# A change to a kernel

A Trainium2 kernel in Tile for eight cores. Each change is traced through the code before it is run; then its result is given, and at the end why.

## The inputs

From the reference program:

~~~python
D_MODEL = 1024
BATCH = 1
SEQ = 256
DEPTH = 1
N_MIXERS = 2
ATTN_HEADS = 8
HEAD_DIM = D_MODEL // ATTN_HEADS
MOBA_BLOCK = 256
MOBA_TOPK = 3
Q_CHUNK = 16
CONV_WIDTH = 3
FFN_HIDDEN = ((-(-8 * D_MODEL // 3) + 255) // 256) * 256
RMS_EPS = 1e-6
N_ATTN_LAYERS = (DEPTH + N_MIXERS - 1) // N_MIXERS
N_CONV_LAYERS = DEPTH // N_MIXERS
kernel_name = "moba_shortconv_hybrid_trunk"
_drawn_inputs = setup_float32
def setup_float32(seed: int = 0) -> dict:
    key = jax.random.key(0)
    ks = jax.random.split(key, 12)
    D, F = D_MODEL, FFN_HIDDEN
    na, nc = N_ATTN_LAYERS, N_CONV_LAYERS
    f32 = jnp.float32
    def w(k, shape, fan_in):
        return jax.random.normal(k, shape, f32) * (fan_in ** -0.5)
    def gain(k, shape):
        return 1.0 + 0.05 * jax.random.normal(k, shape, f32)
    return {
        "x": jax.random.normal(ks[0], (BATCH, SEQ, D), f32),
        "attn_norm": gain(ks[1], (na, D)),
        "attn_w_qkv": w(ks[2], (na, D, 3 * ATTN_HEADS * HEAD_DIM), D),
        "attn_w_o": w(ks[3], (na, ATTN_HEADS * HEAD_DIM, D), ATTN_HEADS * HEAD_DIM),
        "conv_norm": gain(ks[4], (nc, D)),
        "conv_w_in": w(ks[5], (nc, D, 3 * D), D),
        "conv_w": w(ks[6], (nc, CONV_WIDTH, D), CONV_WIDTH),
        "conv_w_out": w(ks[7], (nc, D, D), D),
        "ffn_norm": gain(ks[8], (DEPTH, D)),
        "ffn_w_in": w(ks[9], (DEPTH, D, 2 * F), D),
        "ffn_w_out": w(ks[10], (DEPTH, F, D), F),
        "final_norm": gain(ks[11], (D,)),
    }
def setup_float32(seed=0):
    import zlib
    import numpy as np
    out = dict(_drawn_inputs(seed))
    spreads = {}
    factors = {'attn_norm': 2.971, 'ffn_norm': 3.823}
    for name, (base, spread) in spreads.items():
        noise = np.random.default_rng([zlib.crc32(name.encode()), seed]).standard_normal(out[name].shape)
        drawn = base * np.exp(spread * noise) if base else spread * noise
        out[name] = __import__('jax').numpy.asarray(drawn.astype(out[name].dtype))
    for name, factor in factors.items():
        out[name] = (out[name] * factor).astype(out[name].dtype)
    return out
def setup_inputs():
    return {k: jnp.asarray(v).astype(jnp.bfloat16) for k, v in setup_float32(0).items()}
~~~

## The kernel

This version passes the check below.

~~~python
import concourse.bass as bass
import concourse.tile as tile
from concourse import mybir
BF = mybir.dt.bfloat16
F32 = mybir.dt.float32
I32 = mybir.dt.int32
AF = mybir.ActivationFunctionType
OP = mybir.AluOpType
AX = mybir.AxisListType
ET = mybir.EngineType
D = 1024
S = 256
NT = 2
FC = 352
FJ = ((slice(0, 256, 2), 128), (slice(1, 256, 2), 128), (slice(256, 352), 96))
EPS = 1e-6
SCALE = 128 ** -0.5
RS = SCALE ** 0.5
NEG = -1e30
MESH = ("core_a", "core_b", "hbm")
def input_shard_spec():
    return {
        "attn_w_o": (None, None, MESH),
        "ffn_w_out": (None, None, MESH),
        "ffn_norm": (None, MESH),
        "final_norm": (MESH,),
    }
def kernel(tc, ins, outs):
    nc = tc.nc
    x = ins["x"]
    out = outs[0]
    pid = nc.sync.partition_id()
    pidT = nc.tensor.partition_id()
    def after(inst, other):
        tc.add_manual_dep(inst.ins, other.ins.name,
                          mybir.DependencyInfo(mybir.DependencyClass.Sync, mybir.DependencyReason.DATA), reason="pace")
    with (
        tc.sbuf_pool(name="w", bufs=1) as wp,
        tc.sbuf_pool(name="tmp", bufs=2) as tp,
        tc.psum_pool(name="ps", bufs=5) as pp,
        tc.psum_pool(name="pt", bufs=2) as pt,
        tc.psum_pool(name="pw", bufs=1) as pw,
        tc.manual_schedule(engines={ET.PE, ET.DVE, ET.Activation, ET.Pool, ET.SP}),
    ):
        def acc_tile():
            return pp.tile([128, 512], F32, name="acc")
        def tps_tile():
            return pt.tile([128, 8, 128], BF, name="tps")
        xs = [wp.tile([128, D], BF, name=f"x{h}") for h in range(NT)]
        gn = wp.tile([8, 128], BF, name="gn")
        gn2 = wp.tile([1, 128], BF, name="gn2")
        nc.sync.dma_start(out=xs[0][:], in_=x[0, 0:128, :])
        nc.sync.dma_start(out=gn[:], in_=ins["attn_norm"][0, :].rearrange("(k p) -> k p", p=128))
        nc.sync.dma_start(out=xs[1][:], in_=x[0, 128:256, :])
        wq = [[wp.tile([128, 4, 128], BF, name=f"wq{t}{c}") for c in range(2)] for t in range(3)]
        wqv = ins["attn_w_qkv"][0, :, :].rearrange("(k p) c -> p k c", p=128)
        for t, c in ((0, 0), (1, 0), (0, 1), (1, 1), (2, 0), (2, 1)):
            nc.sync.dma_start(out=wq[t][c][:], in_=wqv[:, c * 4:c * 4 + 4, bass.ds(pid * 128 + t * D, 128)])
        nc.sync.dma_start(out=gn2[:], in_=ins["ffn_norm"][0:1, :])
        wo = wp.tile([128, 8, 128], BF, name="wo")
        wov = ins["attn_w_o"][0, :, :].rearrange("(k p) c -> p k c", p=128)
        for c in range(2):
            nc.sync.dma_start(out=wo[:, c * 4:c * 4 + 4, :], in_=wov[:, c * 4:c * 4 + 4, :])
        wi = [wp.tile([128, 2, 2, FC], BF, name=f"wi{c}") for c in range(4)]
        wiv = ins["ffn_w_in"][0, :, :].rearrange("(k p) c -> p k c", p=128)
        def load_wi(c, dep=None):
            for t in range(2):
                d = nc.sync.dma_start(out=wi[c][:, :, t, :], in_=wiv[:, c * 2:c * 2 + 2, bass.ds(pid * FC + t * 2816, FC)])
                if dep is not None:
                    after(d, dep)
        load_wi(0)
        load_wi(1)
        gfin = wp.tile([128, 128], BF, name="gfin")
        wx = wp.tile([128, 8, 2, 128], BF, name="wx")
        wx2 = wp.tile([96, 8, 128], BF, name="wx2")
        wxv = ins["ffn_w_out"][0, :, :].rearrange("(r f) c -> f r c", r=8)
        def load_wx(dep):
            for c in range(2):
                after(nc.sync.dma_start(out=wx[:, c * 4:c * 4 + 4, :, :].rearrange("p r i c -> p r (i c)"),
                                        in_=wxv[0:256, c * 4:c * 4 + 4, :].rearrange("(p i) r c -> p r i c", i=2)), dep)
            for c in range(2):
                after(nc.sync.dma_start(out=wx2[:, c * 4:c * 4 + 4, :], in_=wxv[256:352, c * 4:c * 4 + 4, :]), dep)
            after(nc.sync.dma_start(out=gfin[:], in_=ins["final_norm"][:].unsqueeze(0).to_broadcast([128, 128])), dep)
        zer = wp.tile([128, 512], BF, name="zer")
        nc.vector.memset(zer[:], 0.0)
        ones = wp.tile([128, 128], BF, name="ones")
        nc.vector.memset(ones[:], 1.0)
        nhalf = wp.tile([128, 2], F32, name="nhalf")
        nc.vector.memset(nhalf[:], -0.5)
        epst = wp.tile([128, 1], F32, name="epst")
        nc.vector.memset(epst[:], EPS)
        warm = wp.tile([128, 1], F32, name="warm")
        nc.scalar.activation(warm[:], epst[:], AF.Exp)
        ident = wp.tile([128, 128], BF, name="ident")
        nc.gpsimd.memset(ident[:], 1.0)
        nc.gpsimd.affine_select(out=ident[:], in_=ident[:], pattern=[[-1, 128]], compare_op=OP.is_equal, fill=0.0,
                                base=0, channel_multiplier=1)
        mask = wp.tile([128, 128], BF, name="mask")
        nc.gpsimd.memset(mask[:], 0.0)
        nc.gpsimd.affine_select(out=mask[:], in_=mask[:], pattern=[[-1, 128]], compare_op=OP.is_ge, fill=NEG,
                                base=0, channel_multiplier=1)
        identf = wp.tile([128, 128], F32, name="identf")
        nc.gpsimd.tensor_copy(identf[:], ident[:])
        wps = pw.tile([128, 512], F32, name="wps")
        def spin(n, cols=512):
            for _ in range(n):
                nc.tensor.matmul(wps[:, 0:cols], zer[:, 0:128], zer[:, 0:cols], start=True, stop=True)
        spin(5)
        g9 = wp.tile([128, 9], F32, name="g9")
        ss = wp.tile([128, 2], F32, name="ss")
        xT = wp.tile([128, 6, S], BF, name="xT")
        xT2 = wp.tile([128, 2, S], BF, name="xT2")
        def xk(k, sl=slice(0, S)):
            return xT[:, k, sl] if k < 6 else xT2[:, k - 6, sl]
        tx2 = pp.tile([128, 2, 512], BF, name="tx2", tag="acc")
        for h in range(NT):
            tx = tps_tile()
            for k in range(6):
                nc.tensor.transpose(tx[:, k, :], xs[h][:, k * 128:(k + 1) * 128], ident[:])
            if h == 0:
                gps = pp.tile([128, 1024], BF, name="gps", tag="acc")
                nc.tensor.transpose(gps[:, 0:8], gn[:], ident[0:8, 0:8])
                nc.vector.tensor_copy(g9[:, 0:8], gps[:, 0:8])
            for k in range(6, 8):
                nc.tensor.transpose(tx2[:, k - 6, h * 128:(h + 1) * 128], xs[h][:, k * 128:(k + 1) * 128], ident[:])
            junk = tp.tile([128, D], BF, name="junk")
            nc.scalar.activation(junk[:], xs[h][:], AF.Square, accum_out=ss[:, h:h + 1])
            nc.vector.tensor_tensor(xT[:, :, h * 128:(h + 1) * 128], tx[:, 0:6, :],
                                    g9[:, 0:6].unsqueeze(2).to_broadcast([128, 6, 128]), OP.mult)
        for k in range(6, 8):
            nc.scalar.activation(xT2[:, k - 6, :], tx2[:, k - 6, 0:S], AF.Copy, scale=g9[:, k:k + 1])
        var = wp.tile([128, 2], F32, name="var")
        rs = wp.tile([128, 2], F32, name="rs")
        r = wp.tile([128, 2], F32, name="r")
        nc.gpsimd.tensor_scalar(var[:], ss[:], 1.0 / (D * SCALE), EPS / SCALE, OP.mult, OP.add)
        nc.gpsimd.tensor_tensor(rs[:], var[:], nhalf[:], OP.pow)
        nc.gpsimd.tensor_scalar(r[:], rs[:], 1.0 / RS, None, OP.mult)
        qa, ka = acc_tile(), acc_tile()
        rb = wp.tile([128, S], F32, name="rb")
        for c in range(2):
            for t, dst in ((0, qa), (1, ka)):
                for k in range(4):
                    nc.tensor.matmul(dst[:, 0:S], wq[t][c][:, k, :], xk(c * 4 + k), start=c + k == 0, stop=c * 4 + k == 7)
                if c == 1 and t == 0:
                    rps = acc_tile()
                    for h in range(NT):
                        nc.tensor.matmul(rps[:, h * 128:(h + 1) * 128], rs[:, h:h + 1].to_broadcast([128, 128]), identf[:],
                                         start=True, stop=True)
                    nc.scalar.copy(rb[:], rps[:, 0:S])
        q = [wp.tile([128, 128], F32, name=f"q{h}") for h in range(NT)]
        kk = [wp.tile([128, 128], F32, name=f"kk{h}") for h in range(NT)]
        v = wp.tile([128, NT, 128], BF, name="v")
        sps = [acc_tile(), acc_tile()]
        for h in range(NT):
            hs = slice(h * 128, (h + 1) * 128)
            nc.vector.tensor_tensor(q[h][:], qa[:, hs], rb[:, hs], OP.mult)
            nc.vector.tensor_tensor(kk[h][:], ka[:, hs], rb[:, hs], OP.mult)
            nc.tensor.matmul(sps[h][:, hs], ident[:], mask[:], start=True, stop=False)
            nc.tensor.matmul(sps[h][:, hs], q[h][:], kk[h][:], start=False, stop=True)
            if h:
                nc.tensor.matmul(sps[h][:, 0:128], q[1][:], kk[0][:], start=True, stop=True)
        atA = [wp.tile([128, 8, 128], BF, name=f"atA{h}") for h in range(NT)]
        x1A = [wp.tile([128, 8, 128], BF, name=f"x1A{h}") for h in range(NT)]
        stA = [wp.tile([128, 8, 1], F32, name=f"stA{h}") for h in range(NT)]
        acA = [[wp.tile([n, 8, 128], BF, name=f"acA{h}{j}") for j, (_, n) in enumerate(FJ)] for h in range(NT)]
        fiA = [wp.tile([128, 8, 65], I32, name=f"fiA{h}") for h in range(NT)]
        shared = [t[:] for t in (*atA, *x1A, *stA, *acA[0], *acA[1], *fiA)]
        with tc.collective(replica_groups=[list(range(8))], shared_outs=shared, sems=14) as cc:
            sems = list(cc.sems)
            def bcast(dst, src):
                sem = sems.pop()
                inc = cc.remote_dma_broadcast_einops(dst, src, remote_sem=sem, repeat="R p f -> S p R f")
                cc.wait_inc(sem, inc, acquire=[dst])
                return cc.last_trigger
            p = [wp.tile([128, (h + 1) * 128], BF, name=f"p{h}") for h in range(NT)]
            for h in range(NT):
                nk = (h + 1) * 128
                nmx = tp.tile([128, 1], F32, name="nmx")
                nc.vector.tensor_reduce(nmx[:], sps[h][:, 0:nk], axis=AX.X, op=OP.max, negate=True)
                sm = tp.tile([128, 1], F32, name="sm")
                nc.scalar.activation(p[h][:], sps[h][:, 0:nk], AF.Exp, bias=nmx[:], accum_out=sm[:])
                rsm = tp.tile([128, 1], F32, name="rsm")
                nc.vector.reciprocal(rsm[:], sm[:])
                nc.vector.tensor_scalar(p[h][:], p[h][:], rsm[:], None, OP.mult)
            for h in range(NT):
                va = acc_tile()
                for k in range(8):
                    nc.tensor.matmul(va[:, 0:128], xk(k, slice(h * 128, (h + 1) * 128)), wq[2][k // 4][:, k % 4, :],
                                     start=k == 0, stop=k == 7)
                nc.vector.tensor_scalar(v[:, h, :], va[:, 0:128], r[:, h:h + 1], None, OP.mult)
            at = [wp.tile([128, 128], BF, name=f"at{h}") for h in range(NT)]
            for h in range(NT):
                tps = tps_tile()
                for j in range(h + 1):
                    nc.tensor.transpose(tps[:, j, :], p[h][:, j * 128:(j + 1) * 128], ident[:])
                pT = tp.tile([128, 2, 128], BF, name="pT")
                nc.scalar.copy(pT[:, 0:h + 1, :], tps[:, 0:h + 1, :])
                acc = acc_tile()
                for j in range(h + 1):
                    nc.tensor.matmul(acc[:, 0:128], v[:, j, :], pT[:, j, :], start=j == 0, stop=j == h)
                last = nc.vector.tensor_copy(at[h][:], acc[:, 0:128])
                bcast(atA[h][:], at[h][:])
                load_wi(2 + h, last)
            xoT = wp.tile([128, NT, 128], BF, name="xoT")
            xoG = wp.tile([128, NT, 128], F32, name="xoG")
            tps = tps_tile()
            nc.tensor.transpose(tps[:, 2, 0:1], gn2[:], ident[0:1, 0:1])
            for h in range(NT):
                nc.tensor.transpose(tps[:, h, :], xs[h][:, bass.ds(pidT * 128, 128)], ident[:])
            nc.vector.tensor_copy(g9[:, 8:9], tps[:, 2, 0:1])
            nc.vector.tensor_copy(xoT[:], tps[:, 0:2, :])
            nc.vector.tensor_scalar(xoG[:], xoT[:], g9[:, 8:9], None, OP.mult)
            x1b = [None] * NT
            for h in range(NT):
                acc = acc_tile()
                for k in range(8):
                    nc.tensor.matmul(acc[:, 0:128], wo[:, k, :], atA[h][:, k, :], start=k == 0, stop=k == 7)
                xg = wp.tile([128, 128], BF, name=f"xg{h}")
                last = nc.vector.scalar_tensor_tensor(xg[:], acc[:, 0:128], g9[:, 8:9], xoG[:, h, :], OP.mult, OP.add)
                bcast(x1A[h][:], xg[:])
                b = wp.tile([128, 128], BF, name=f"x1b{h}")
                x1b[h] = b
                nc.vector.tensor_tensor(b[:], acc[:, 0:128], xoT[:, h, :], OP.add)
                sq = tp.tile([128, 128], BF, name="sq")
                nc.scalar.activation(sq[:], b[:], AF.Square)
                sacc = acc_tile()
                nc.tensor.matmul(sacc[:, 0:1], sq[:], ones[:, 0:1], start=True, stop=True)
                st = wp.tile([128, 1], F32, name=f"st{h}")
                nc.scalar.copy(st[:], sacc[:, 0:1])
                bcast(stA[h][:], st[:])
            load_wx(last)
            hr = wp.tile([128, 2], F32, name="hr")
            hr2 = wp.tile([128, 2], F32, name="hr2")
            def ffn_norm(h):
                s2 = tp.tile([128, 1], F32, name="s2")
                nc.vector.reduce_sum(s2[:], stA[h][:, :, 0], axis=AX.X)
                v2 = tp.tile([128, 1], F32, name="v2")
                nc.gpsimd.tensor_scalar(v2[:], s2[:], 1.0 / D, EPS, OP.mult, OP.add)
                r2 = tp.tile([128, 1], F32, name="r2")
                nc.gpsimd.tensor_tensor(r2[:], v2[:], nhalf[:, 0:1], OP.pow)
                nc.gpsimd.tensor_scalar(hr[:, h:h + 1], r2[:], 0.5, None, OP.mult)
                nc.gpsimd.tensor_tensor(hr2[:, h:h + 1], hr[:, h:h + 1], r2[:], OP.mult)
            def up(gu, h, j, k):
                sl, n = FJ[j]
                nc.tensor.matmul(gu[:, 0:2 * n].rearrange("p (t n) -> p t n", t=2), x1A[h][:, k, :],
                                 wi[k // 2][:, k % 2, :, sl], start=k == 0, stop=k == 7)
            def glu(gu, h, j):
                n = FJ[j][1]
                t = tp.tile([128, 128], F32, name="t")
                nc.scalar.activation(t[:, 0:n], gu[:, 0:n], AF.Tanh, scale=hr[:, h:h + 1])
                a = tp.tile([128, 128], F32, name="a")
                nc.vector.scalar_tensor_tensor(a[:, 0:n], t[:, 0:n], 1.0, gu[:, 0:n], OP.add, OP.mult)
                b = wp.tile([128, n], BF, name=f"b{h}{j}")
                nc.vector.scalar_tensor_tensor(b[:], a[:, 0:n], hr2[:, h:h + 1], gu[:, n:2 * n], OP.mult, OP.mult)
                return b
            def send(b, h, j):
                n = FJ[j][1]
                tps = tps_tile()
                nc.tensor.transpose(tps[:n, 0, :], b[:], ident[:])
                bT = wp.tile([n, 128], BF, name=f"bT{h}{j}")
                nc.scalar.copy(bT[:], tps[:n, 0, :])
                bcast(acA[h][j][:], bT[:])
            ffn_norm(0)
            ffn_norm(1)
            gus = [acc_tile() for _ in FJ]
            for k in range(8):
                for j in range(3):
                    up(gus[j], 0, j, k)
            bs = [glu(gus[j], 0, j) for j in range(3)]
            prev = None
            for j in range(3):
                gu = acc_tile()
                for k in range(8):
                    up(gu, 1, j, k)
                if j == 0:
                    for jj in range(3):
                        send(bs[jj], 0, jj)
                b = glu(gu, 1, j)
                if prev is not None:
                    send(prev, 1, j - 1)
                prev = b
            send(prev, 1, 2)
            nc.scalar.activation(warm[:], epst[:], AF.Sqrt)
            for h in range(NT):
                acc = acc_tile()
                nc.tensor.matmul(acc[:, 0:128], x1b[h][:], ident[:], start=True, stop=False)
                for j in range(3):
                    for rr in range(8):
                        nc.tensor.matmul(acc[:, 0:128], acA[h][j][:, rr, :], wx[:, rr, j, :] if j < 2 else wx2[:, rr, :],
                                         start=False, stop=j == 2 and rr == 7)
                fi = wp.tile([128, 65], I32, name=f"fi{h}")
                junk2 = tp.tile([128, 128], BF, name="junk2")
                nc.scalar.activation(junk2[:], acc[:, 0:128], AF.Square, accum_out=fi[:, 64:65].bitcast(F32))
                nc.vector.tensor_tensor(fi[:, 0:64].bitcast(BF), acc[:, 0:128], gfin[:], OP.mult)
                bcast(fiA[h][:], fi[:])
            for h in range(NT):
                s3 = tp.tile([128, 1], F32, name="s3")
                nc.vector.reduce_sum(s3[:], fiA[h][:, :, 64:65].bitcast(F32).rearrange("p r o -> p (r o)"), axis=AX.X)
                sd = tp.tile([128, 1], F32, name="sd")
                nc.scalar.activation(sd[:], s3[:], AF.Sqrt, bias=epst[:], scale=1.0 / D)
                r3 = tp.tile([128, 1], F32, name="r3")
                nc.vector.reciprocal(r3[:], sd[:])
                o = tp.tile([128, 8, 128], BF, name="o")
                nc.vector.tensor_scalar(o[:], fiA[h][:, :, 0:64].bitcast(BF), r3[:], None, OP.mult)
                nc.sync.dma_start(out=out[0, h * 128:(h + 1) * 128, :], in_=o[:].rearrange("p r c -> p (r c)"))
~~~

## The check

Each version is built for the chip and then run in the instruction-level simulator with its race detector on. The run must end, and the outputs must be finite and agree with the reference within bounds. A version can fail by a data race, a semaphore race, a deadlock, NaN or inf, wrong values, a read of memory that it has not written, or a refusal by the build. The simulator fills memory that was never written with NaN and refuses most reads of bytes that still belong to an earlier tile. Tile gives a tile its slot at its first write; tiles of one tag take their slots in the order in which the code first writes them, while other ready work may be reordered; a deadlock over slots is found when the kernel is built.

## Change 1, to the kernel above

~~~diff
--- before.py
+++ after.py
@@ -50,8 +50,8 @@
         gn = wp.tile([8, 128], BF, name="gn")
         gn2 = wp.tile([1, 128], BF, name="gn2")
         nc.sync.dma_start(out=xs[0][:], in_=x[0, 0:128, :])
-        nc.sync.dma_start(out=gn[:], in_=ins["attn_norm"][0, :].rearrange("(k p) -> k p", p=128))
-        nc.sync.dma_start(out=xs[1][:], in_=x[0, 128:256, :])
+        nc.scalar.dma_start(out=gn[:], in_=ins["attn_norm"][0, :].rearrange("(k p) -> k p", p=128))
+        nc.scalar.dma_start(out=xs[1][:], in_=x[0, 128:256, :])
         wq = [[wp.tile([128, 4, 128], BF, name=f"wq{t}{c}") for c in range(2)] for t in range(3)]
         wqv = ins["attn_w_qkv"][0, :, :].rearrange("(k p) c -> p k c", p=128)
         for t, c in ((0, 0), (1, 0), (0, 1), (1, 1), (2, 0), (2, 1)):
@@ -101,6 +101,8 @@
                                 base=0, channel_multiplier=1)
         identf = wp.tile([128, 128], F32, name="identf")
         nc.gpsimd.tensor_copy(identf[:], ident[:])
+        identh = wp.tile([128, 128], F32, name="identh")
+        nc.gpsimd.tensor_scalar(identh[:], ident[:], 0.5 * D ** 0.5, None, OP.mult)
         wps = pw.tile([128, 512], F32, name="wps")
         def spin(n, cols=512):
             for _ in range(n):
@@ -112,21 +114,21 @@
         xT2 = wp.tile([128, 2, S], BF, name="xT2")
         def xk(k, sl=slice(0, S)):
             return xT[:, k, sl] if k < 6 else xT2[:, k - 6, sl]
+        gps = pp.tile([128, 1024], BF, name="gps", tag="acc")
+        nc.tensor.transpose(gps[:, 0:8], gn[:], ident[0:8, 0:8])
+        nc.vector.tensor_copy(g9[:, 0:8], gps[:, 0:8])
         tx2 = pp.tile([128, 2, 512], BF, name="tx2", tag="acc")
         for h in range(NT):
             tx = tps_tile()
             for k in range(6):
                 nc.tensor.transpose(tx[:, k, :], xs[h][:, k * 128:(k + 1) * 128], ident[:])
-            if h == 0:
-                gps = pp.tile([128, 1024], BF, name="gps", tag="acc")
-                nc.tensor.transpose(gps[:, 0:8], gn[:], ident[0:8, 0:8])
-                nc.vector.tensor_copy(g9[:, 0:8], gps[:, 0:8])
             for k in range(6, 8):
                 nc.tensor.transpose(tx2[:, k - 6, h * 128:(h + 1) * 128], xs[h][:, k * 128:(k + 1) * 128], ident[:])
             junk = tp.tile([128, D], BF, name="junk")
             nc.scalar.activation(junk[:], xs[h][:], AF.Square, accum_out=ss[:, h:h + 1])
-            nc.vector.tensor_tensor(xT[:, :, h * 128:(h + 1) * 128], tx[:, 0:6, :],
-                                    g9[:, 0:6].unsqueeze(2).to_broadcast([128, 6, 128]), OP.mult)
+            for a, b in ((0, 4), (4, 6)):
+                nc.vector.tensor_tensor(xT[:, a:b, h * 128:(h + 1) * 128], tx[:, a:b, :],
+                                        g9[:, a:b].unsqueeze(2).to_broadcast([128, b - a, 128]), OP.mult)
         for k in range(6, 8):
             nc.scalar.activation(xT2[:, k - 6, :], tx2[:, k - 6, 0:S], AF.Copy, scale=g9[:, k:k + 1])
         var = wp.tile([128, 2], F32, name="var")
@@ -135,37 +137,52 @@
         nc.gpsimd.tensor_scalar(var[:], ss[:], 1.0 / (D * SCALE), EPS / SCALE, OP.mult, OP.add)
         nc.gpsimd.tensor_tensor(rs[:], var[:], nhalf[:], OP.pow)
         nc.gpsimd.tensor_scalar(r[:], rs[:], 1.0 / RS, None, OP.mult)
-        qa, ka = acc_tile(), acc_tile()
+        qk = [acc_tile(), acc_tile()]
         rb = wp.tile([128, S], F32, name="rb")
-        for c in range(2):
-            for t, dst in ((0, qa), (1, ka)):
+        def proj(t, c, h):
+            for k in range(4):
+                nc.tensor.matmul(qk[h][:, t * 128:(t + 1) * 128], wq[t][c][:, k, :], xk(c * 4 + k, slice(h * 128, (h + 1) * 128)),
+                                 start=c + k == 0, stop=c * 4 + k == 7)
+        for h in range(NT):
+            proj(0, 0, h)
+            proj(1, 0, h)
+        proj(0, 1, 0)
+        proj(0, 1, 1)
+        rps = acc_tile()
+        for h in range(NT):
+            nc.tensor.matmul(rps[:, h * 128:(h + 1) * 128], rs[:, h:h + 1].to_broadcast([128, 128]), identf[:],
+                             start=True, stop=True)
+        nc.scalar.copy(rb[:], rps[:, 0:S])
+        proj(1, 1, 0)
+        proj(1, 1, 1)
+        qs = [wp.tile([128, 2, 128], F32, name=f"qs{h}") for h in range(NT)]
+        v = wp.tile([128, NT, 128], BF, name="v")
+        for h in range(NT):
+            nc.vector.tensor_tensor(qs[h][:], qk[h][:, 0:256].rearrange("p (t n) -> p t n", t=2),
+                                    rb[:, h * 128:(h + 1) * 128].unsqueeze(1).to_broadcast([128, 2, 128]), OP.mult)
+        va = [acc_tile(), acc_tile()]
+        def vproj(c):
+            for h in range(NT):
                 for k in range(4):
-                    nc.tensor.matmul(dst[:, 0:S], wq[t][c][:, k, :], xk(c * 4 + k), start=c + k == 0, stop=c * 4 + k == 7)
-                if c == 1 and t == 0:
-                    rps = acc_tile()
-                    for h in range(NT):
-                        nc.tensor.matmul(rps[:, h * 128:(h + 1) * 128], rs[:, h:h + 1].to_broadcast([128, 128]), identf[:],
-                                         start=True, stop=True)
-                    nc.scalar.copy(rb[:], rps[:, 0:S])
-        q = [wp.tile([128, 128], F32, name=f"q{h}") for h in range(NT)]
-        kk = [wp.tile([128, 128], F32, name=f"kk{h}") for h in range(NT)]
-        v = wp.tile([128, NT, 128], BF, name="v")
+                    nc.tensor.matmul(va[h][:, 0:128], xk(c * 4 + k, slice(h * 128, (h + 1) * 128)), wq[2][c][:, k, :],
+                                     start=c + k == 0, stop=c * 4 + k == 7)
+        vproj(0)
         sps = [acc_tile(), acc_tile()]
         for h in range(NT):
             hs = slice(h * 128, (h + 1) * 128)
-            nc.vector.tensor_tensor(q[h][:], qa[:, hs], rb[:, hs], OP.mult)
-            nc.vector.tensor_tensor(kk[h][:], ka[:, hs], rb[:, hs], OP.mult)
             nc.tensor.matmul(sps[h][:, hs], ident[:], mask[:], start=True, stop=False)
-            nc.tensor.matmul(sps[h][:, hs], q[h][:], kk[h][:], start=False, stop=True)
+            nc.tensor.matmul(sps[h][:, hs], qs[h][:, 0, :], qs[h][:, 1, :], start=False, stop=True)
             if h:
-                nc.tensor.matmul(sps[h][:, 0:128], q[1][:], kk[0][:], start=True, stop=True)
+                nc.tensor.matmul(sps[h][:, 0:128], qs[1][:, 0, :], qs[0][:, 1, :], start=True, stop=True)
+        vproj(1)
         atA = [wp.tile([128, 8, 128], BF, name=f"atA{h}") for h in range(NT)]
         x1A = [wp.tile([128, 8, 128], BF, name=f"x1A{h}") for h in range(NT)]
         stA = [wp.tile([128, 8, 1], F32, name=f"stA{h}") for h in range(NT)]
         acA = [[wp.tile([n, 8, 128], BF, name=f"acA{h}{j}") for j, (_, n) in enumerate(FJ)] for h in range(NT)]
-        fiA = [wp.tile([128, 8, 65], I32, name=f"fiA{h}") for h in range(NT)]
-        shared = [t[:] for t in (*atA, *x1A, *stA, *acA[0], *acA[1], *fiA)]
-        with tc.collective(replica_groups=[list(range(8))], shared_outs=shared, sems=14) as cc:
+        fsA = [wp.tile([128, 8, 1], F32, name=f"fsA{h}") for h in range(NT)]
+        fiA = [wp.tile([128, 8, 128], BF, name=f"fiA{h}") for h in range(NT)]
+        shared = [t[:] for t in (*atA, *x1A, *stA, *acA[0], *acA[1], *fsA, *fiA)]
+        with tc.collective(replica_groups=[list(range(8))], shared_outs=shared, sems=16) as cc:
             sems = list(cc.sems)
             def bcast(dst, src):
                 sem = sems.pop()
@@ -173,113 +190,104 @@
                 cc.wait_inc(sem, inc, acquire=[dst])
                 return cc.last_trigger
             p = [wp.tile([128, (h + 1) * 128], BF, name=f"p{h}") for h in range(NT)]
-            for h in range(NT):
-                nk = (h + 1) * 128
-                nmx = tp.tile([128, 1], F32, name="nmx")
-                nc.vector.tensor_reduce(nmx[:], sps[h][:, 0:nk], axis=AX.X, op=OP.max, negate=True)
+            rsm = [wp.tile([128, 1], F32, name=f"rsm{h}") for h in range(NT)]
+            nmx = [wp.tile([128, 1], F32, name=f"nmx{h}") for h in range(NT)]
+            for h in range(NT):
+                nc.vector.tensor_reduce(nmx[h][:], sps[h][:, 0:(h + 1) * 128], axis=AX.X, op=OP.max, negate=True)
+            for h in range(NT):
                 sm = tp.tile([128, 1], F32, name="sm")
-                nc.scalar.activation(p[h][:], sps[h][:, 0:nk], AF.Exp, bias=nmx[:], accum_out=sm[:])
-                rsm = tp.tile([128, 1], F32, name="rsm")
-                nc.vector.reciprocal(rsm[:], sm[:])
-                nc.vector.tensor_scalar(p[h][:], p[h][:], rsm[:], None, OP.mult)
-            for h in range(NT):
-                va = acc_tile()
-                for k in range(8):
-                    nc.tensor.matmul(va[:, 0:128], xk(k, slice(h * 128, (h + 1) * 128)), wq[2][k // 4][:, k % 4, :],
-                                     start=k == 0, stop=k == 7)
-                nc.vector.tensor_scalar(v[:, h, :], va[:, 0:128], r[:, h:h + 1], None, OP.mult)
+                nc.scalar.activation(p[h][:], sps[h][:, 0:(h + 1) * 128], AF.Exp, bias=nmx[h][:], accum_out=sm[:])
+                nc.vector.reciprocal(rsm[h][:], sm[:])
+                if h == 0:
+                    nc.scalar.activation(v[:, 0, :], va[0][:, 0:128], AF.Copy, scale=r[:, 0:1])
+                    nc.vector.tensor_scalar(v[:, 1, :], va[1][:, 0:128], r[:, 1:2], None, OP.mult)
             at = [wp.tile([128, 128], BF, name=f"at{h}") for h in range(NT)]
+            lasts = []
             for h in range(NT):
                 tps = tps_tile()
                 for j in range(h + 1):
                     nc.tensor.transpose(tps[:, j, :], p[h][:, j * 128:(j + 1) * 128], ident[:])
                 pT = tp.tile([128, 2, 128], BF, name="pT")
                 nc.scalar.copy(pT[:, 0:h + 1, :], tps[:, 0:h + 1, :])
+                den = acc_tile()
+                nc.tensor.matmul(den[:, 0:128], rsm[h][:].to_broadcast([128, 128]), identf[:], start=True, stop=True)
+                dn = tp.tile([128, 128], F32, name="dn")
+                nc.scalar.copy(dn[:], den[:, 0:128])
                 acc = acc_tile()
                 for j in range(h + 1):
                     nc.tensor.matmul(acc[:, 0:128], v[:, j, :], pT[:, j, :], start=j == 0, stop=j == h)
-                last = nc.vector.tensor_copy(at[h][:], acc[:, 0:128])
+                lasts.append(nc.vector.tensor_tensor(at[h][:], acc[:, 0:128], dn[:], OP.mult))
                 bcast(atA[h][:], at[h][:])
-                load_wi(2 + h, last)
-            xoT = wp.tile([128, NT, 128], BF, name="xoT")
-            xoG = wp.tile([128, NT, 128], F32, name="xoG")
             tps = tps_tile()
             nc.tensor.transpose(tps[:, 2, 0:1], gn2[:], ident[0:1, 0:1])
-            for h in range(NT):
-                nc.tensor.transpose(tps[:, h, :], xs[h][:, bass.ds(pidT * 128, 128)], ident[:])
             nc.vector.tensor_copy(g9[:, 8:9], tps[:, 2, 0:1])
-            nc.vector.tensor_copy(xoT[:], tps[:, 0:2, :])
-            nc.vector.tensor_scalar(xoG[:], xoT[:], g9[:, 8:9], None, OP.mult)
             x1b = [None] * NT
             for h in range(NT):
                 acc = acc_tile()
+                nc.tensor.matmul(acc[:, 0:128], xs[h][:, bass.ds(pidT * 128, 128)], ident[:], start=True, stop=False)
                 for k in range(8):
-                    nc.tensor.matmul(acc[:, 0:128], wo[:, k, :], atA[h][:, k, :], start=k == 0, stop=k == 7)
+                    nc.tensor.matmul(acc[:, 0:128], wo[:, k, :], atA[h][:, k, :], start=False, stop=k == 7)
                 xg = wp.tile([128, 128], BF, name=f"xg{h}")
-                last = nc.vector.scalar_tensor_tensor(xg[:], acc[:, 0:128], g9[:, 8:9], xoG[:, h, :], OP.mult, OP.add)
+                lasts.append(nc.vector.tensor_scalar(xg[:], acc[:, 0:128], g9[:, 8:9], None, OP.mult))
                 bcast(x1A[h][:], xg[:])
+                sq = tp.tile([128, 128], BF, name="sq")
+                nc.scalar.activation(sq[:], acc[:, 0:128], AF.Square)
                 b = wp.tile([128, 128], BF, name=f"x1b{h}")
                 x1b[h] = b
-                nc.vector.tensor_tensor(b[:], acc[:, 0:128], xoT[:, h, :], OP.add)
-                sq = tp.tile([128, 128], BF, name="sq")
-                nc.scalar.activation(sq[:], b[:], AF.Square)
+                nc.vector.tensor_copy(b[:], acc[:, 0:128])
                 sacc = acc_tile()
                 nc.tensor.matmul(sacc[:, 0:1], sq[:], ones[:, 0:1], start=True, stop=True)
                 st = wp.tile([128, 1], F32, name=f"st{h}")
-                nc.scalar.copy(st[:], sacc[:, 0:1])
+                last = nc.scalar.copy(st[:], sacc[:, 0:1])
                 bcast(stA[h][:], st[:])
+            load_wi(2, lasts[0])
+            load_wi(3, lasts[2])
             load_wx(last)
-            hr = wp.tile([128, 2], F32, name="hr")
-            hr2 = wp.tile([128, 2], F32, name="hr2")
+            rr = [wp.tile([128, 128], F32, name=f"rr{h}") for h in range(NT)]
+            hr = [wp.tile([128, 1], F32, name=f"hr{h}") for h in range(NT)]
             def ffn_norm(h):
                 s2 = tp.tile([128, 1], F32, name="s2")
                 nc.vector.reduce_sum(s2[:], stA[h][:, :, 0], axis=AX.X)
-                v2 = tp.tile([128, 1], F32, name="v2")
-                nc.gpsimd.tensor_scalar(v2[:], s2[:], 1.0 / D, EPS, OP.mult, OP.add)
-                r2 = tp.tile([128, 1], F32, name="r2")
-                nc.gpsimd.tensor_tensor(r2[:], v2[:], nhalf[:, 0:1], OP.pow)
-                nc.gpsimd.tensor_scalar(hr[:, h:h + 1], r2[:], 0.5, None, OP.mult)
-                nc.gpsimd.tensor_tensor(hr2[:, h:h + 1], hr[:, h:h + 1], r2[:], OP.mult)
+                nc.gpsimd.tensor_scalar(hr[h][:], s2[:], D * EPS, -0.5, OP.add, OP.pow)
+            def ffn_norm2(h):
+                rps = acc_tile()
+                nc.tensor.matmul(rps[:, 0:128], hr[h][:].to_broadcast([128, 128]), identh[:], start=True, stop=True)
+                nc.scalar.copy(rr[h][:], rps[:, 0:128])
             def up(gu, h, j, k):
                 sl, n = FJ[j]
-                nc.tensor.matmul(gu[:, 0:2 * n].rearrange("p (t n) -> p t n", t=2), x1A[h][:, k, :],
-                                 wi[k // 2][:, k % 2, :, sl], start=k == 0, stop=k == 7)
+                for t in range(2):
+                    nc.tensor.matmul(gu[0:n, t * 128:(t + 1) * 128], wi[k // 2][:, k % 2, t, sl], x1A[h][:, k, :],
+                                     start=k == 0, stop=k == 7)
             def glu(gu, h, j):
                 n = FJ[j][1]
+                gs = tp.tile([128, 128], F32, name="gs")
+                nc.vector.tensor_tensor(gs[:n], gu[:n, 0:128], rr[h][:n], OP.mult)
                 t = tp.tile([128, 128], F32, name="t")
-                nc.scalar.activation(t[:, 0:n], gu[:, 0:n], AF.Tanh, scale=hr[:, h:h + 1])
-                a = tp.tile([128, 128], F32, name="a")
-                nc.vector.scalar_tensor_tensor(a[:, 0:n], t[:, 0:n], 1.0, gu[:, 0:n], OP.add, OP.mult)
-                b = wp.tile([128, n], BF, name=f"b{h}{j}")
-                nc.vector.scalar_tensor_tensor(b[:], a[:, 0:n], hr2[:, h:h + 1], gu[:, n:2 * n], OP.mult, OP.mult)
-                return b
-            def send(b, h, j):
-                n = FJ[j][1]
-                tps = tps_tile()
-                nc.tensor.transpose(tps[:n, 0, :], b[:], ident[:])
-                bT = wp.tile([n, 128], BF, name=f"bT{h}{j}")
-                nc.scalar.copy(bT[:], tps[:n, 0, :])
-                bcast(acA[h][j][:], bT[:])
+                nc.scalar.activation(t[:n], gs[:n], AF.Tanh)
+                us = tp.tile([128, 128], F32, name="us")
+                nc.vector.tensor_tensor(us[:n], gu[:n, 128:256], rr[h][:n], OP.mult)
+                m = tp.tile([128, 128], F32, name="m")
+                nc.vector.scalar_tensor_tensor(m[:n], gs[:n], 2.0, us[:n], OP.mult, OP.mult)
+                b = wp.tile([n, 128], BF, name=f"b{h}{j}")
+                nc.vector.scalar_tensor_tensor(b[:], t[:n], 1.0, m[:n], OP.add, OP.mult)
+                bcast(acA[h][j][:], b[:])
             ffn_norm(0)
             ffn_norm(1)
             gus = [acc_tile() for _ in FJ]
             for k in range(8):
                 for j in range(3):
                     up(gus[j], 0, j, k)
-            bs = [glu(gus[j], 0, j) for j in range(3)]
-            prev = None
+                if k == 4:
+                    ffn_norm2(0)
+            for j in range(3):
+                glu(gus[j], 0, j)
             for j in range(3):
                 gu = acc_tile()
                 for k in range(8):
                     up(gu, 1, j, k)
                 if j == 0:
-                    for jj in range(3):
-                        send(bs[jj], 0, jj)
-                b = glu(gu, 1, j)
-                if prev is not None:
-                    send(prev, 1, j - 1)
-                prev = b
-            send(prev, 1, 2)
+                    ffn_norm2(1)
+                glu(gu, 1, j)
             nc.scalar.activation(warm[:], epst[:], AF.Sqrt)
             for h in range(NT):
                 acc = acc_tile()
@@ -288,18 +296,23 @@
                     for rr in range(8):
                         nc.tensor.matmul(acc[:, 0:128], acA[h][j][:, rr, :], wx[:, rr, j, :] if j < 2 else wx2[:, rr, :],
                                          start=False, stop=j == 2 and rr == 7)
-                fi = wp.tile([128, 65], I32, name=f"fi{h}")
+                fs = wp.tile([128, 1], F32, name=f"fs{h}")
+                fi = wp.tile([128, 128], BF, name=f"fi{h}")
                 junk2 = tp.tile([128, 128], BF, name="junk2")
-                nc.scalar.activation(junk2[:], acc[:, 0:128], AF.Square, accum_out=fi[:, 64:65].bitcast(F32))
-                nc.vector.tensor_tensor(fi[:, 0:64].bitcast(BF), acc[:, 0:128], gfin[:], OP.mult)
+                nc.scalar.activation(junk2[:], acc[:, 0:128], AF.Square, accum_out=fs[:])
+                bcast(fsA[h][:], fs[:])
+                nc.vector.tensor_tensor(fi[:], acc[:, 0:128], gfin[:], OP.mult)
                 bcast(fiA[h][:], fi[:])
             for h in range(NT):
                 s3 = tp.tile([128, 1], F32, name="s3")
-                nc.vector.reduce_sum(s3[:], fiA[h][:, :, 64:65].bitcast(F32).rearrange("p r o -> p (r o)"), axis=AX.X)
+                nc.vector.reduce_sum(s3[:], fsA[h][:, :, 0], axis=AX.X)
                 sd = tp.tile([128, 1], F32, name="sd")
                 nc.scalar.activation(sd[:], s3[:], AF.Sqrt, bias=epst[:], scale=1.0 / D)
                 r3 = tp.tile([128, 1], F32, name="r3")
                 nc.vector.reciprocal(r3[:], sd[:])
                 o = tp.tile([128, 8, 128], BF, name="o")
-                nc.vector.tensor_scalar(o[:], fiA[h][:, :, 0:64].bitcast(BF), r3[:], None, OP.mult)
-                nc.sync.dma_start(out=out[0, h * 128:(h + 1) * 128, :], in_=o[:].rearrange("p r c -> p (r c)"))
+                for c in range(2):
+                    cs = slice(c * 4, c * 4 + 4)
+                    nc.vector.tensor_scalar(o[:, cs, :], fiA[h][:, cs, :], r3[:], None, OP.mult)
+                    nc.sync.dma_start(out=out[0, h * 128:(h + 1) * 128, c * 512:c * 512 + 512],
+                                      in_=o[:, cs, :].rearrange("p r c -> p (r c)"))
~~~

### Trace

1. Hunks in the diff's order.
 - `gn` and `xs[1]` load from the `nc.scalar` queue.
 - New `identh`, [128,128] F32, written on gpsimd.
 - The `pp.tile` call of `gps` now precedes that of `tx2`; the `xT` multiply is split 0:4 and 4:6.
 - `qa`/`ka` become `qk[0]`/`qk[1]`, one bank per token half, with q in columns 0:128 and k in 128:256. `qs` replaces `q`/`kk`; `va` is split into `vproj(0)` and `vproj(1)`.
 - `fsA` is added, `fiA` becomes BF, sems go from 14 to 16.
 - Softmax division moves behind the value matmul through `den`/`dn`.
 - The residual enters the `wo` accumulation through an identity matmul; `xoT`/`xoG` go. `load_wi(2)` and `load_wi(3)` move later.
 - `ffn_norm` is shortened, with `ffn_norm2` and `rr`; `up` emits the transposed result in two matmuls per k; `glu` is rewritten; `send` is removed.
 - The tail sends `fs` and `fi` separately and stores each half of the output in two pieces.

2. Loads. Can `nc.scalar.dma_start` carry a plain copy? The Trainium skill's DMA page lists ACT as an HWDGE issuer. `gn` and `xs[1]` are whole fresh tiles with no earlier user, and the transposes read them under the same names. Tile supplies the semaphores. Closed.

3. `identh` is `ident` times 0.5*32 = 16, written on gpsimd from SBUF to SBUF after `affine_select` finishes `ident`. Its reader is the matmul in `ffn_norm2`, much later. Closed.

4. Slots of `acc` (5 buffers). First writes run gps 1, tx2 2, qk0 3, qk1 4, rps 5, va0 1, va1 2, then sps0, sps1, den0, acc, den1, acc. Does va1 get slot 2? `tx2` is released by the two `AF.Copy` activations, which precede `xT2` use. Does sps0 get a slot? `rps` is released by the `rb` copy and `qk[0]` by the `qs[0]` multiply, which needs `rb`, whose matmuls stand earlier on PE. The activation writing `v[:, 0, :]`, which releases `va[0]`, follows only Exp on ACT, and Exp needs sps0. The next tiles are wo-acc, sacc, wo-acc, sacc, the three gus, the `ffn_norm2(0)` tile, gu, the `ffn_norm2(1)` tile. The last can take the slot of the `ffn_norm2(0)` tile, freed by the copy into `rr[0]`, earlier on ACT. No cycle.

5. PSUM bits of `qk`. The lines are `nc.tensor.matmul(qk[h][:, t * 128:(t + 1) * 128], ...` with `start=c + k == 0, stop=c * 4 + k == 7`. A tile [128,512] F32 is 2048 bytes per partition, exactly one bank. Both t=0 and t=1 write all four quadrants of that bank. Are two groups open in it at once?
 For h=0: `proj(0, 0, h)` k=0 starts, overwriting columns 0:128 and setting their bits; k=1..3 add, giving q over chunks 0..3. `proj(1, 0, h)` k=0 also has start=True.
 The Trainium skill's PSUM page says such a matmul clears the written-bits of the whole 2 KiB bank over the written quadrants, not merely its own columns, and leaves data alone. So the bits of columns 0:128 are now clear, while 128:256 become set.
 Next for this bank is `proj(0, 1, 0)`, k=0, chunk 4, start = (1+0==0) = False. At columns 0:128 the bit is clear, so the product overwrites the partial sum. k=1..3 then add. Q holds chunks 4..7 only.
 `proj(1, 1, 0)` finds its own bits still set, since nothing started in between, so k is complete. For h=1 in `qk[1]` the sequence is the same.
 Could PE order rescue it? The page states matmuls start and complete in program order, and PE is in the manual schedule. The loss is certain: the group for q lost 512 of its 1024 input features. The value stays finite.

6. Does anything read NaN because of this? Each column is written by a matmul before `qs[h]` reads it. The scores come out finite; the later softmax uses a row maximum. No NaN from here.

7. `sps`: in `sps[1]` the third matmul starts on columns 0:128 after the group in 128:256 has finished, so cleared bits no longer matter there. `va[0]` and `va[1]` are separate banks, each with one group: `vproj(0)` starts once, `vproj(1)` adds. `sps` starts between them in other banks. Closed.

8. Softmax. `rsm[h][:].to_broadcast([128, 128])` as stationary against `identf` gives rsm[n] on every partition; `acc` has value channels on partitions and queries on columns, so `acc * dn` scales by query. Closed by the shapes.

9. Residual. `xs[h][:, bass.ds(pidT * 128, 128)]` against `ident` gives [channel, token] and starts; eight `wo` products follow with start=False in the same columns. No other start enters that bank before stop: `sacc` has its own tile. `xg` is then (x + attention) times gain. Closed.

10. `up`. For each k, t=0 writes `gu[0:n, 0:128]` and t=1 writes `gu[0:n, 128:256]`, both with `start=k == 0`, in one bank. At k=0, t=0 starts; then t=1 starts and clears t=0's bits. At k=1, t=0 has start=False on clear bits and overwrites the k=0 product; k=2..7 add. The gate loses chunk 0 of 8, while the up half keeps all eight. For j=2, n=96 covers three whole quadrants and the effect is the same. The old single matmul with a [p,2,n] output had one start per bank, so this loss is new with the split. It occurs in all six (h, j) tiles.

11. `glu` algebra: `hr` = (s2 + D*EPS)^-0.5 = rstd/32, times 16 gives rr = rstd/2. `gs` = g/2, `us` = u/2, m = 2*gs*us = gu/2, b = (1+tanh(g/2))*gu/2, which is silu(g)*u. Only the gate's sum is wrong. `for rr in range(8)` rebinds the name `rr` after the last `glu` call has been traced, so the shadowing is harmless.

12. Semaphores: atA 2, x1A 2, stA 2, acA 6, fsA 2, fiA 2 add up to 16, matching `sems=16`; each pop is used once. `shared` includes `*fsA`. `load_wi(2, lasts[0])` waits on at[0], `load_wi(3, lasts[2])` on xg[0], `load_wx(last)` on the `st[1]` copy; all are traced earlier, so no cycle forms on SP.

13. Tail: `fs` gets the accumulator, `fi` the gained row, and the stores cover columns c*512 to c*512+512. Writers precede readers. Closed.

14. Size of the error. Q computed from half its features changes all attention scores. Independently, dropping one eighth of the gate's features gives an error near sqrt(1/8), about 35% of a typical gate, in every hidden unit, with `ffn_norm` raised by 3.823 so the feed-forward term is large. Neither can hide within rounding-level bounds.

15. Weighing: no build fault, ordering fault or deadlock was found, and on the chip the written-bit rule raises no error of its own. The q loss in step 5 comes first and holds on every schedule; the gate loss in step 10 is equally certain. The forecast is a run that ends with finite outputs that disagree with the reference.

Verdict before the run: it gives wrong values (chance of passing: 3 in 100).

### Result

The version was refused by the build.

~~~text
AssertionError: tensor_scalar on nc.gpsimd: op0=add and op1=pow must each be one of bypass, add, subtract, mult, max, min, is_equal, is_gt, is_ge, is_le, is_lt, the Pool engine's TENSOR_SCALAR op set (neuron-cc: NCC_IXCG966 "Instruction engine check failed (Pool)"; a bit-vector op pair is a Vector-engine-only form there, NCC_IBIR766). not_equal and the bit-vector ops run on nc.vector.tensor_scalar; divide, pow, mod and abs_max on neither engine's tensor_scalar
~~~

## Trying a fix

The message refuses a gpsimd tensor_scalar with op0=add and op1=pow, since pow is outside that form's listed ops. The change brought it in with `nc.gpsimd.tensor_scalar(hr[h][:], s2[:], D * EPS, -0.5, OP.add, OP.pow)`. Step 11 checked only its algebra. The same message rules pow out of VectorE's tensor_scalar too. A repair can use the add alone, then gpsimd `tensor_tensor` with `nhalf` as exponent, as the passing kernel does for `rs`. No other printed tensor_scalar uses pow. The refusal also hid the written-bit losses of steps 5 and 10: a second start in a shared bank clears an unfinished group's bits. Each q or gate group must finish before its neighbour starts. The order already used in `sps[1]` supplies that and keeps the banks and transposed layout.

~~~diff
--- before.py
+++ after.py
@@ -146,5 +146,4 @@
         for h in range(NT):
             proj(0, 0, h)
-            proj(1, 0, h)
         proj(0, 1, 0)
         proj(0, 1, 1)
@@ -154,6 +153,7 @@
                              start=True, stop=True)
         nc.scalar.copy(rb[:], rps[:, 0:S])
-        proj(1, 1, 0)
-        proj(1, 1, 1)
+        for h in range(NT):
+            proj(1, 0, h)
+            proj(1, 1, h)
         qs = [wp.tile([128, 2, 128], F32, name=f"qs{h}") for h in range(NT)]
         v = wp.tile([128, NT, 128], BF, name="v")
@@ -249,14 +249,15 @@
                 s2 = tp.tile([128, 1], F32, name="s2")
                 nc.vector.reduce_sum(s2[:], stA[h][:, :, 0], axis=AX.X)
-                nc.gpsimd.tensor_scalar(hr[h][:], s2[:], D * EPS, -0.5, OP.add, OP.pow)
+                v2 = tp.tile([128, 1], F32, name="v2")
+                nc.gpsimd.tensor_scalar(v2[:], s2[:], D * EPS, None, OP.add)
+                nc.gpsimd.tensor_tensor(hr[h][:], v2[:], nhalf[:, 0:1], OP.pow)
             def ffn_norm2(h):
                 rps = acc_tile()
                 nc.tensor.matmul(rps[:, 0:128], hr[h][:].to_broadcast([128, 128]), identh[:], start=True, stop=True)
                 nc.scalar.copy(rr[h][:], rps[:, 0:128])
-            def up(gu, h, j, k):
+            def up(gu, h, j, k, t):
                 sl, n = FJ[j]
-                for t in range(2):
-                    nc.tensor.matmul(gu[0:n, t * 128:(t + 1) * 128], wi[k // 2][:, k % 2, t, sl], x1A[h][:, k, :],
-                                     start=k == 0, stop=k == 7)
+                nc.tensor.matmul(gu[0:n, t * 128:(t + 1) * 128], wi[k // 2][:, k % 2, t, sl], x1A[h][:, k, :],
+                                 start=k == 0, stop=k == 7)
             def glu(gu, h, j):
                 n = FJ[j][1]
@@ -275,8 +276,9 @@
             ffn_norm(1)
             gus = [acc_tile() for _ in FJ]
-            for k in range(8):
-                for j in range(3):
-                    up(gus[j], 0, j, k)
-                if k == 4:
+            for t in range(2):
+                for k in range(8):
+                    for j in range(3):
+                        up(gus[j], 0, j, k, t)
+                if t == 0:
                     ffn_norm2(0)
             for j in range(3):
@@ -284,6 +286,7 @@
             for j in range(3):
                 gu = acc_tile()
-                for k in range(8):
-                    up(gu, 1, j, k)
+                for t in range(2):
+                    for k in range(8):
+                        up(gu, 1, j, k, t)
                 if j == 0:
                     ffn_norm2(1)
~~~

The pow now runs in the gpsimd form the passing kernel already builds, and `v2` adds only two small slots. Every shared bank finishes one column group before the next starts, so cleared bits touch finished sums alone. Slot order in `acc` is unchanged. Remaining risks are other build limits hidden behind the first refusal, such as the 16 semaphores, and a race in the changed tail. A pass is the likelier outcome. Chance of passing: 83 in 100.

The patched version passed the check.

The pass confirms that the build accepts the separate add and power. The fault is cured; the patched version was not run on a chip. The q and gate hunks were not tested alone. "Each q or gate group must finish" is too strong: by the PSUM page's rule on the bits, a start on only the bank's first matmul would also keep the sums. The reorder gives up k work before chunk 4 and the pairing of gate and up per `k`.

## Why change 1 failed

The refusal message states the deciding rule: each op of a Pool `tensor_scalar` has to come from that form's own set. Before the change, `ffn_norm` was protected because its `tensor_scalar` lines used only `OP.mult` and `OP.add`, and the power was a separate `tensor_tensor` against `nhalf`. The bank sharing is a separate matter, which a refused build never reaches.

The trace in hindsight. Step 11 left out the deciding check. Its algebra holds, but it did not test whether the instruction that computes `hr` accepts its ops. Step 15 then said that no build fault was found. The printed hint was that every `pow` in the passing code is a `tensor_tensor` against `nhalf`, a tile of -0.5 that would hardly be needed if `tensor_scalar` took `pow` with an immediate. That hint raises the question; the rule itself is in the message.

Steps 5 and 10 named a second fault, which follows from the PSUM page's rule on a second start in a bank. The patched version reorders those groups, so it does not have it. Its effect on values was not run here. A build refusal precedes any value, so the forecast in step 15 of a run that ends with finite, wrong outputs was false, and the verdict with it.

To carry over. When a change gives a `tensor_scalar` a new op or moves it to another engine, check each op against the set that this instruction form accepts on that engine, as well as the algebra.
